# A change to a kernel

A Trainium2 kernel in Tile for eight cores. Each change is traced through the code before it is run; then its result is given, and at the end why.

## The inputs

From the reference program:

~~~python
D_MODEL = 1024
BATCH = 1
SEQ = 1024
DEPTH = 1
MIX_WIDTH = D_MODEL
C_CONV = MIX_WIDTH // 2
CONV_HEADS = 8
C_POOL = MIX_WIDTH - C_CONV
POOL_WINDOWS = (2, 4, 8, 16)
N_POOL_GROUPS = len(POOL_WINDOWS)
POOL_GROUP = C_POOL // N_POOL_GROUPS
CONV_K = 31
D_FF = ((8 * D_MODEL // 3 + 255) // 256) * 256
D_PLE = 256
EPS = 1e-6
kernel_name = "hybrid_conformer_conv_multiscale_pool_block"
_drawn_inputs = setup_float32
def setup_float32(seed: int = 0) -> dict:
    key = jax.random.key(0)
    ks = jax.random.split(key, 20)
    L, D = DEPTH, D_MODEL
    n = lambda k, shape, fan: jax.random.normal(k, shape, jnp.float32) * (fan ** -0.5)
    gain = lambda k, shape: 1.0 + 0.05 * jax.random.normal(k, shape, jnp.float32)
    return {
        "x": jax.random.normal(ks[0], (BATCH, SEQ, D), jnp.float32),
        "p": jax.random.normal(ks[1], (DEPTH, BATCH, SEQ, D_PLE), jnp.float32),
        "g_mix": gain(ks[2], (L, D)),
        "w_in": n(ks[3], (L, D, 2 * C_CONV + C_POOL), D),
        "conv_w": n(ks[4], (L, CONV_K, C_CONV), CONV_K),
        "conv_b": 0.02 * jax.random.normal(ks[5], (L, C_CONV), jnp.float32),
        "ln_g": gain(ks[6], (L, C_CONV)),
        "ln_b": 0.02 * jax.random.normal(ks[7], (L, C_CONV), jnp.float32),
        "pool_w": n(ks[8], (L, N_POOL_GROUPS, POOL_GROUP, POOL_GROUP), POOL_GROUP),
        "pool_scale": gain(ks[9], (L, C_POOL)),
        "w_out": n(ks[10], (L, MIX_WIDTH, D), MIX_WIDTH),
        "g_ffn": gain(ks[11], (L, D)),
        "w_gate_up": n(ks[12], (L, D, 2 * D_FF), D),
        "w_down": n(ks[13], (L, D_FF, D), D_FF),
        "g_ple_gate": gain(ks[14], (L, D)),
        "w_ple_gate": n(ks[15], (L, D, D), D),
        "w_ple_up": n(ks[16], (L, D_PLE, D), D_PLE),
        "g_ple_post": gain(ks[17], (L, D)),
        "g_final": gain(ks[18], (D,)),
    }
def setup_float32(seed=0):
    import zlib
    import numpy as np
    out = dict(_drawn_inputs(seed))
    spreads = {}
    factors = {'conv_b': 3.937, 'ln_b': 8.0, 'g_ple_gate': 8.0, 'g_ple_post': 3.139}
    for name, (base, spread) in spreads.items():
        noise = np.random.default_rng([zlib.crc32(name.encode()), seed]).standard_normal(out[name].shape)
        drawn = base * np.exp(spread * noise) if base else spread * noise
        out[name] = __import__('jax').numpy.asarray(drawn.astype(out[name].dtype))
    for name, factor in factors.items():
        out[name] = (out[name] * factor).astype(out[name].dtype)
    return out
def setup_inputs():
    return {k: jnp.asarray(v).astype(jnp.bfloat16) for k, v in setup_float32(0).items()}
~~~

## The kernel

This version passes the check below.

~~~python
import numpy as np
from concourse import mybir, bass
from concourse.libnrt import PhysicalAddress, get_dma_mask_from_physical, logical_to_physical_core_id
from concourse.masks import make_identity
AF = mybir.ActivationFunctionType
OP = mybir.AluOpType
BF = mybir.dt.bfloat16
F32 = mybir.dt.float32
EPS = 1e-6
FF = 1408
NP = 11
OWN_FIRST = 4
HU = 32
HV = 16
def input_shard_spec():
    return {
        "p": (None, None, ("core_a", "core_b", "hbm"), None),
        "w_down": (None, "hbm", None),
    }
def _inv_counts():
    c = np.zeros((8, 128, 512), np.float32)
    t = np.arange(128)
    for r in range(8):
        for g, w in enumerate((2, 4, 8, 16)):
            cnt = np.minimum(128 * r + t + 1, w).astype(np.float32)
            c[r, :, 128 * g:128 * (g + 1)] = (1.0 / cnt)[None, :]
    return c
def _halo_mask():
    m = np.ones((8, 32, 1), np.float32)
    m[0] = 0.0
    return m
def kernel(tc, ins, outs):
    nc = tc.nc
    V, S, G, T = nc.vector, nc.scalar, nc.gpsimd, nc.tensor
    out = outs[0]
    x = ins["x"]
    mtab = nc.inline_tensor(_halo_mask(), name="mtab")
    ctab = nc.inline_tensor(_inv_counts(), name="ctab")
    sync_info = mybir.DependencyInfo(mybir.DependencyClass.Sync, mybir.DependencyReason.DATA)
    ET = mybir.EngineType
    with tc.sbuf_pool(name="sb", bufs=1) as sb, \
            tc.tile_pool(name="ps", bufs=8, space=bass.MemoryType.PSUM) as pp, \
            tc.manual_schedule(engines={ET.PE, ET.DVE, ET.Activation, ET.Pool, ET.SP}):
        def bank(name, shape=(128, 512), dt=F32):
            return pp.tile(list(shape), dt, name=name, tag="bank")
        def st(shape, dt, name, **kw):
            return sb.tile(list(shape), dt, name=name, **kw)
        def load(o, i, eng=None):
            return (eng or nc.sync).dma_start(out=o, in_=i)
        def rows(ap):
            return ap.rearrange("(k p) f -> p k f", p=128)
        def mm(o, l, r, start, stop):
            T.matmul(o, l, r, start=start, stop=stop, skip_group_check=True)
        def addr(core):
            phys = logical_to_physical_core_id(core, 0, trn_type="TRN2")
            return phys, PhysicalAddress.from_phys(phys)
        def send(i, target, pairs):
            for arm in tc.SwitchCoreId([ET.Pool], n=128):
                r = arm.logical % 8
                to = target(r)
                if to is None:
                    continue
                me, _ = addr(arm.logical)
                phys, pa = addr(arm.logical - r + to)
                mask = 0xffff if phys // 2 == me // 2 else get_dma_mask_from_physical(me, phys)
                for dst, src in pairs:
                    cc.remote_dma(dst(r), src, remote_sem=cc.sems[i if isinstance(i, int) else i(r)], pid=pa.pnc, routing_id=pa.rid,
                                  dma_engine_mask=mask, local_sem=cc.sems[S_L])
                    sent[arm.logical] = sent.get(arm.logical, 0) + bin(mask).count("1")
        def incs(src_rank, dst_rank):
            return 16 if src_rank // 4 == dst_rank // 4 else 8
        xg = st((128, 2, 8, 128), BF, "xg")
        R2 = st((128, 2, 128), F32, "R2")
        recv = st((128, 1024), BF, "recv")
        fin = st((128, 2, 8, 512), BF, "fin")
        fr4 = st((128, 8), F32, "fr4")
        coll = tc.collective(replica_groups=[list(range(8))],
                             shared_outs=[xg[:], R2[:], recv[:], fin[:], fr4[:]], sems=11)
        cc = coll.__enter__()
        S_X, S_R, S_D, S_F, S_L = 0, 1, 2, 2, 10
        sent = {}
        wab2 = [st((128, 4, 1024), BF, f"wab{k}", tag="w12", bufs=4) for k in range(2)]
        wab = [wab2[k // 4][:, k % 4, :] for k in range(8)]
        load(wab[0], ins["w_in"][0, 0:128, 0:1024], S)
        gmr = st((8, 128), BF, "gmr")
        load(gmr[:], ins["g_mix"][0].rearrange("(k p) -> k p", p=128), S)
        sa = st((124, 128), BF, "sa")
        load(sa[:], ins["conv_w"][0].rearrange("j (c p) -> (j c) p", p=128), S)
        S.preload_act_table(AF.Silu)
        pid = nc.sync.partition_id()
        hb = pid % 2
        xr = st((128, 1024), BF, "xr")
        load(xr[:], x[0, bass.ds(pid * 128, 128), :])
        xh = st((HU, 1024), BF, "xh")
        load(xh[:], x[0, bass.ds((pid * 128 + 1024 - HU) % 1024, HU), :])
        wvv = st((128, 8, 512), BF, "wvv", tag="wv8")
        for k in range(1, 8):
            load(wab[k], ins["w_in"][0, 128 * k:128 * k + 128, 0:1024])
            if k == 3:
                mask = st((HU, 1), F32, "mask")
                load(mask[:], mtab[bass.ds(pid, 1), :, :].rearrange("o p c -> (o p) c"))
        convb = st((1, 512), BF, "convb")
        load(convb[:], ins["conv_b"][:, :])
        for c in range(2):
            load(wvv[:, 4 * c:4 * c + 4, :], rows(ins["w_in"][0, 512 * c:512 * c + 512, 1024:1536]))
        poolw = st((128, 4, 128), BF, "poolw")
        load(poolw[:], ins["pool_w"][0].rearrange("g c d -> c g d"))
        psb = st((128, 512), BF, "psb")
        load(psb[:], ins["pool_scale"][:, :].broadcast_to([128, 512]))
        sv = st((24, 128), BF, "sv")
        load(sv[0:4, :], ins["ln_g"][0].rearrange("(k p) -> k p", p=128))
        load(sv[4:8, :], ins["ln_b"][0].rearrange("(k p) -> k p", p=128))
        load(sv[8:16, :], ins["g_ffn"][0].rearrange("(k p) -> k p", p=128))
        load(sv[16:24, :], ins["g_ple_gate"][0].rearrange("(k p) -> k p", p=128))
        cons = st((128, 4, 128), F32, "cons")
        wout = st((128, 8, 1024), BF, "wout", tag="wo")
        for c in (1, 0):
            load(wout[:, 4 * c:4 * c + 4, :], rows(ins["w_out"][0, 512 * c:512 * c + 512, :]))
            if c:
                load(cons[:], ctab[bass.ds(pid, 1), :, :].rearrange("o p (g t) -> (o p) g t", g=4))
        wz = st((128, 512), BF, "wz")
        V.memset(wz[:], 0.0)
        ident = st((128, 128), BF, "ident")
        make_identity(nc, ident[:])
        nh = st((128, 2), F32, "nh")
        G.memset(nh[:], -0.5)
        onesf = st((128, 128), F32, "onesf")
        V.memset(onesf[:], 1.0)
        ones1 = st((1, 128), BF, "ones1")
        V.memset(ones1[:], 1.0)
        onesc = st((128, 1), BF, "onesc")
        V.memset(onesc[:], 1.0)
        hident = st((128, 128), BF, "hident")
        V.tensor_scalar(hident[:], ident[:], 0.5, None, OP.mult)
        ssx = st((128, 2), F32, "ssx")
        V.memset(ssx[:], 1.0)
        warm = bank("warm")
        pgm = bank("pgm", (128, 8), BF)
        psw = bank("psw", (128, 124), BF)
        for i in range(7):
            mm(warm[:], wz[:, 0:128], wz[:], True, True)
            if i == 4:
                T.transpose(pgm[:], gmr[:], ident[0:8, 0:8])
                T.transpose(psw[:], sa[:], ident[0:124, 0:124])
        def rsq(dst, src, scale, f=1.0, n=1):
            tmp = st((128, n), F32, f"rq_{dst.name}")
            V.tensor_scalar(tmp[:], src, scale / (f * f), EPS / (f * f), OP.mult, OP.add)
            G.tensor_tensor(dst[:], tmp[:], nh[:, 0:n], OP.pow)
        gm = st((128, 8), F32, "gm")
        V.tensor_copy(gm[:], pgm[:])
        wc2 = st((128, 124, 2), BF, "wc2")
        V.tensor_copy(wc2[:], psw[:, :, None].broadcast_to([128, 124, 2]))
        W = HU + 128
        hT = st((128, 8, W), BF, "hT")
        junk = st((128, 1024), BF, "junk")
        S.activation(junk[:], xr[:], AF.Square, accum_out=ssx[:, 0:1])
        pt = [bank(f"pt{q}", (128, 4, W), BF) for q in range(2)]
        for k in range(8):
            T.transpose(pt[k // 4][:, k % 4, HU:], xr[:, 128 * k:128 * k + 128], ident[:])
        for k in range(8):
            T.transpose(pt[k // 4][:, k % 4, 0:HU], xh[:, 128 * k:128 * k + 128], ident[0:HU, 0:HU])
        for k in range(4):
            V.tensor_scalar(hT[:, k, :], pt[0][:, k, :], gm[:, k:k + 1], None, OP.mult)
        for k in range(4, 8):
            S.activation(hT[:, k, :], pt[1][:, k - 4, :], AF.Copy, scale=gm[:, k:k + 1])
        S.activation(junk[0:HU, :], xh[:], AF.Square, accum_out=ssx[0:HU, 1:2])
        diag = st((128, 4, 31, 128), BF, "diag", tag="dg")
        wv = wc2[:].rearrange("p (j c) o -> p c j o", c=4)
        hi2 = hident[:].rearrange("p (m o) -> p m o", o=2)
        def dg(e, c, j0, j1):
            n = j1 - j0
            e.tensor_tensor(diag[:, c, j0:j1, :].rearrange("p j (m o) -> p j m o", o=2),
                            hi2[:, None, :, :].broadcast_to([128, n, 64, 2]),
                            wv[:, c, j0:j1, None, :].broadcast_to([128, n, 64, 2]), OP.mult)
        r1 = st((128, 2), F32, "r1")
        dg1 = st((128, 128), F32, "dg1")
        dgh = st((HU, HU), F32, "dgh")
        dg(G, 0, 24, 31)
        dg(V, 0, 0, 12)
        dg(V, 0, 12, 24)
        rsq(r1, ssx[:], 1.0 / 1024, n=2)
        dg(V, 1, 0, 12)
        V.tensor_scalar(dg1[:], ident[:], r1[:, 0:1], None, OP.mult)
        V.tensor_scalar(dgh[:], ident[0:HU, 0:HU], r1[0:HU, 1:2], mask[:, 0:1], OP.mult, OP.mult)
        dg(V, 1, 12, 24)
        for c in range(1, 4):
            dg(G, c, 24, 31)
        pb = [bank(f"pb{i}", (128, 2, W)) for i in range(2)]
        pa = [bank(f"pa{i}", (128, 2, W)) for i in range(2)]
        pR1 = bank("pR1", (128, W))
        R1 = st((128, W), F32, "R1")
        for k in range(8):
            for grp, off in ((pb, 512), (pa, 0)):
                for m in range(4):
                    mm(grp[m // 2][:, m % 2, :], wab[k][:, off + 128 * m:off + 128 * m + 128], hT[:, k, :], k == 0 and m % 2 == 0, k == 7)
            if k == 5:
                mm(pR1[:, HU:], onesf[:], dg1[:], True, True)
                mm(pR1[:, 0:HU], onesf[0:HU, :], dgh[:], False, True)
                S.activation(R1[:], pR1[:], AF.Copy)
        E = HV + 128
        u = st((128, 4, W), BF, "u")
        v = st((128, 4, E), BF, "v")
        tb = st((128, 4, W), BF, "tb")
        ar = st((128, 4, W), BF, "ar")
        R1b = R1[:, None, :].broadcast_to([128, 2, W])
        for i in range(2):
            sl = slice(2 * i, 2 * i + 2)
            V.tensor_tensor(tb[:, sl, :], pb[i][:], R1b, OP.mult)
            S.activation(tb[:, sl, :], tb[:, sl, :], AF.Tanh, scale=0.5)
            V.tensor_tensor(ar[:, sl, :], pa[i][:], R1b, OP.mult)
            V.scalar_tensor_tensor(u[:, sl, :], tb[:, sl, :], 1.0, ar[:, sl, :], OP.add, OP.mult)
        pv = [bank(f"pv{i}", (128, 2, E)) for i in range(2)]
        def v_mms(k0, k1):
            for k in range(k0, k1):
                for m in range(4):
                    mm(pv[m // 2][:, m % 2, :], wvv[:, k, 128 * m:128 * m + 128], hT[:, k, HU - HV:], k == 0 and m % 2 == 0, k == 7)
        v_mms(0, 4)
        py = [bank(f"py{i}", (128, 256)) for i in range(2)]
        bst = st((128, 2, 6), F32, "bst")
        mixT = st((128, 8, 128), BF, "mixT")
        def conv(c):
            p = py[c // 2]
            if c % 2 == 0:
                mm(p[:], ones1[:], convb[:, 128 * c:128 * c + 256], True, False)
            for j in range(31):
                mm(p[:, 128 * (c % 2):128 * (c % 2) + 128], u[:, c, j + 2:j + 130], diag[:, c, j, :], False, j == 30)
            if c % 2 == 1:
                V.bn_stats(bst[:, c // 2, :], p[:])
        conv(0)
        v_mms(4, 8)
        dg(V, 2, 0, 12)
        pw = st((128, 4, 128), BF, "pw")
        V.tensor_tensor(pw[:], poolw[:], psb[:].rearrange("p (g d) -> p g d", g=4), OP.mult)
        for i in range(2):
            V.tensor_tensor(v[:, 2 * i:2 * i + 2, :], pv[i][:], R1[:, None, HU - HV:].broadcast_to([128, 2, E]), OP.mult)
        dg(V, 2, 12, 24)
        s2 = st((128, 4, E), BF, "s2")
        s4 = st((128, 3, E), BF, "s4")
        V.tensor_tensor(s2[:, :, 1:E], v[:, :, 1:E], v[:, :, 0:E - 1], OP.add)
        V.tensor_tensor(s4[:, :, 3:E], s2[:, 1:4, 3:E], s2[:, 1:4, 1:E - 2], OP.add)
        conv(1)
        dg(V, 3, 0, 12)
        dg(V, 3, 12, 24)
        chunks = [(0, 3), (3, 6), (6, 9), (9, 11)]
        wgu = []
        def load_gu(ci):
            a, b = chunks[ci]
            w = (b - a) * 128
            wgu.append(st((128, 2, 8, w), BF, f"wgu{a}", tag="w12", bufs=4))
            return [load(wgu[ci][:, s], rows(ins["w_gate_up"][0, :, bass.ds(hb * FF + (s * 2816 + a * 128), w)])) for s in range(2)]
        load_gu(0)
        load_gu(1)
        conv(2)
        psv = bank("psv", (128, 24), BF)
        T.transpose(psv[:], sv[:], ident[0:24, 0:24])
        cols = st((128, 24), F32, "cols")
        S.activation(cols[:], psv[:], AF.Copy)
        pq = bank("pq", (128, 4, 128))
        pq2 = bank("pq2", (128, 4, 128))
        first = True
        for g, srcs in ((0, [s2[:, 0, HV:]]), (1, [s4[:, 0, HV:]]),
                        (2, [s4[:, 1, HV - 4 * i:E - 4 * i] for i in range(2)]),
                        (3, [s4[:, 2, HV - 4 * i:E - 4 * i] for i in range(4)])):
            for i, s in enumerate(srcs):
                mm(pq[:, g, :], pw[:, g, :], s, first, i == len(srcs) - 1)
                first = False
            mm(pq2[:, g, :], pw[:, g, :], v[:, g, HV:], g == 0, True)
        qt = st((128, 4, 128), F32, "qt")
        V.tensor_tensor(qt[:], pq[:], cons[:], OP.mult)
        V.tensor_tensor(mixT[:, 4:8, :], qt[:], pq2[:], OP.subtract)
        conv(3)
        LG, LB, GF, GP = 0, 4, 8, 16
        mv = st((128, 2), F32, "mv")
        V.bn_aggr(mv[:], bst[:])
        rl = st((128, 1), F32, "rl")
        rsq(rl, mv[:, 1:2], 1.0)
        po = [bank(f"po{i}", (128, 2, 128)) for i in range(4)]
        for m in range(8):
            mm(po[m // 2][:, m % 2, :], xr[:, 128 * m:128 * m + 128], ident[:], m % 2 == 0, False)
        yn = st((128, 512), BF, "yn")
        za = st((128, 2, 128), BF, "za")
        pyt = [bank(f"pyt{i}", (128, 2, 128), BF) for i in range(2)]
        def q_part(k):
            for m in range(8):
                mm(po[m // 2][:, m % 2, :], wout[:, k, 128 * m:128 * m + 128], mixT[:, k, :], False, False)
        def yn_t(i):
            V.tensor_scalar(yn[:, 256 * i:256 * i + 256], py[i][:], mv[:, 0:1], rl[:, 0:1], OP.subtract, OP.mult)
            for c in range(2):
                T.transpose(pyt[i][:, c, :], yn[:, 256 * i + 128 * c:256 * i + 128 * c + 128], ident[:])
        for k in range(4, 7):
            q_part(k)
        yn_t(0)
        q_part(7)
        yn_t(1)
        for c in range(2):
            S.activation(mixT[:, c, :], pyt[0][:, c, :], AF.Silu, scale=cols[:, LG + c:LG + c + 1], bias=cols[:, LB + c:LB + c + 1])
        for c in range(2):
            V.tensor_scalar(za[:, c, :], pyt[1][:, c, :], cols[:, LG + 2 + c:LG + 3 + c], cols[:, LB + 2 + c:LB + 3 + c], OP.mult, OP.add)
        S.activation(mixT[:, 2:4, :], za[:], AF.Silu)
        for k in range(2):
            q_part(k)
        for i in range(4):
            for k in range(2, 4):
                for m in range(2 * i, 2 * i + 2):
                    mm(po[i][:, m % 2, :], wout[:, k, 128 * m:128 * m + 128], mixT[:, k, :], False, k == 3)
        x1 = st((128, 8, 128), BF, "x1")
        sq = st((128, 8, 128), BF, "sq")
        for i in range(4):
            for m in range(2 * i, 2 * i + 2):
                g = cols[:, GF + m:GF + m + 1]
                if i % 2 == 0:
                    V.tensor_scalar(xg[:, 0, m, :], po[i][:, m % 2, :], g, None, OP.mult)
                else:
                    xgcp = S.activation(xg[:, 0, m, :], po[i][:, m % 2, :], AF.Copy, scale=g)
        pair = lambda r: r ^ 1
        send(S_X, pair, [(lambda r: xg[:, 1], xg[:, 0])])
        for i in (1, 3, 0, 2):
            S.activation(sq[:, 2 * i:2 * i + 2, :], po[i][:], AF.Square)
        for i in (0, 2, 1, 3):
            V.tensor_copy(x1[:, 2 * i:2 * i + 2, :], po[i][:])
        def gu_mm(i, s, half, ps):
            ci = next(c for c, (a, b) in enumerate(chunks) if a <= i < b)
            a = chunks[ci][0]
            for k in range(8):
                lhs = wgu[ci][:, s, k, 128 * (i - a):128 * (i - a) + 128]
                if half is None:
                    mm(ps[:, s, :, :], lhs, xg[:, :, k, :], k == 0 and s == 0, k == 7)
                else:
                    mm(ps[:, s, half, :], lhs, xg[:, half, k, :], k == 0 and s == 0 and half == 0, k == 7)
        act = st((128, NP, 2, 128), BF, "act")
        gub = {}
        for i in range(OWN_FIRST):
            gub[i] = bank(f"gu{i}", (128, 2, 2, 128))
            gu_mm(i, 0, 0, gub[i])
            if i == 3:
                pR = bank("pR", (128, 128))
                mm(pR[:], onesf[:], dg2[:], True, True)
                r2cp = V.tensor_copy(R2[:, 0, :], pR[:])
                send(S_R, pair, [(lambda r: R2[:, 1], R2[:, 0])])
            gu_mm(i, 1, 0, gub[i])
            if i == 1:
                pss = bank("pss", (128, 1))
                for k in range(8):
                    mm(pss[:], sq[:, k, :], onesc[:], k == 0, k == 7)
                r2 = st((128, 1), F32, "r2")
                rsq(r2, pss[:], 1.0 / 1024)
                dg2 = st((128, 128), F32, "dg2")
                V.tensor_scalar(dg2[:], ident[:], r2[:, 0:1], None, OP.mult)
        def gate_load(ld, ins):
            tc.add_manual_dep(ld.ins, ins.ins.name, sync_info, reason="leave the queues free for the pair exchange")
        gate_load(load_gu(2)[0], xgcp)
        gated = load_gu(3)
        gate_load(gated[0], r2cp)
        wpg = st((128, 8, 1024), BF, "wpg", tag="wo")
        wpl = [load(wpg[:, 4 * c:4 * c + 4, :], rows(ins["w_ple_gate"][0, 512 * c:512 * c + 512, :])) for c in range(2)]
        wdn = st((128, NP, 1024), BF, "wdn", tag="dg")
        for a, b in ((0, 4), (4, 8), (8, 11)):
            load(wdn[:, a:b, :], rows(ins["w_down"][0, 128 * a:128 * b, :]))
        prow = st((128, 256), BF, "prow")
        load(prow[:], ins["p"][0, 0])
        wpu = st((128, 2, 1024), BF, "wpu", tag="wv8")
        load(wpu[:], rows(ins["w_ple_up"][0]))
        gpost = st((128, 1024), BF, "gpost")
        load(gpost[:], ins["g_ple_post"][:, :].broadcast_to([128, 1024]))
        gfin = st((128, 1024), BF, "gfin")
        load(gfin[:], ins["g_final"].rearrange("(o f) -> o f", o=1).broadcast_to([128, 1024]))
        cc.wait_inc(cc.sems[S_X], 16, acquire=[xg[:, 1]])
        cc.wait_inc(cc.sems[S_R], 16, acquire=[R2[:, 1]])
        R2b = R2[:].rearrange("p h t -> p (h t)")[:, None, :].broadcast_to([128, 2, 256])
        for i in range(NP):
            if i in gub:
                ps = gub[i]
                for s in range(2):
                    gu_mm(i, s, 1, ps)
            else:
                ps = bank(f"gu{i}", (128, 2, 2, 128))
                for s in range(2):
                    gu_mm(i, s, None, ps)
            t = st((128, 2, 256), BF, "gut", tag="gut", bufs=3)
            V.tensor_tensor(t[:], ps[:].rearrange("p s h t -> p s (h t)"), R2b, OP.mult)
            sg = st((128, 256), BF, "sg", tag="sg", bufs=3)
            S.activation(sg[:], t[:, 0, :], AF.Silu)
            V.tensor_tensor(act[:, i].rearrange("p h t -> p (h t)"), sg[:], t[:, 1, :], OP.mult)
            if i >= 7:
                for k in range(2 * (i - 7), 2 * (i - 7) + 2):
                    V.tensor_scalar(wpg[:, k, :], wpg[:, k, :], cols[:, GP + k:GP + k + 1], None, OP.mult)
        snd = st((128, 1024), BF, "snd")
        pd = [bank(f"pd{i}") for i in range(2)]
        for k in range(NP):
            for i in range(2):
                mm(pd[i][:], act[:, k, 1, :], wdn[:, k, 512 * i:512 * i + 512], k == 0, k == NP - 1)
        V.tensor_copy(snd[:, 0:512], pd[0][:])
        S.activation(snd[:, 512:1024], pd[1][:], AF.Copy)
        send(S_D, pair, [(lambda r: recv[:], snd[:])])
        ppT = bank("ppT", (128, 2, 128), BF)
        for k in range(2):
            T.transpose(ppT[:, k, :], prow[:, 128 * k:128 * k + 128], ident[:])
        pT = st((128, 2, 128), BF, "pT")
        V.tensor_copy(pT[:], ppT[:])
        p2s = [(0, 512), (512, 768), (768, 1024)]
        p2 = [bank(f"p2{i}", (128, b - a)) for i, (a, b) in enumerate(p2s)]
        for k in range(4):
            mm(p2[0][:], act[:, k, 0, :], wdn[:, k, 0:512], k == 0, False)
        pe = [bank(f"pe{i}") for i in range(2)]
        for i in range(2):
            for k in range(2):
                mm(pe[i][:], pT[:, k, :], wpu[:, k, 512 * i:512 * i + 512], k == 0, k == 1)
        sse = st((128, 2), F32, "sse")
        for i in range(2):
            S.activation(junk[:, 0:512], pe[i][:], AF.Square, accum_out=sse[:, i:i + 1])
        sse1 = st((128, 1), F32, "sse1")
        V.tensor_tensor(sse1[:], sse[:, 0:1], sse[:, 1:2], OP.add)
        re = st((128, 1), F32, "re")
        rsq(re, sse1[:], 1.0 / 1024, f=0.5)
        e = st((128, 1024), BF, "e")
        for i in range(2):
            V.scalar_tensor_tensor(e[:, 512 * i:512 * i + 512], pe[i][:], re[:, 0:1], gpost[:, 512 * i:512 * i + 512], OP.mult, OP.mult)
        for k in range(4, NP):
            mm(p2[0][:], act[:, k, 0, :], wdn[:, k, 0:512], False, False)
        x2r = st((128, 1024), BF, "x2r")
        x2T = st((128, 8, 128), BF, "x2T")
        ss2 = st((128, 3), F32, "ss2")
        ce = st((128, 1024), F32, "ce")
        cc.wait_inc(cc.sems[S_D], 16, acquire=[recv[:]])
        def residual(i):
            a, b = p2s[i]
            for m in range(a // 128, b // 128):
                mm(p2[i][:, 128 * m - a:128 * m - a + 128], x1[:, m, :], ident[:], False, False)
            mm(p2[i][:], ident[:], recv[:, a:b], False, True)
        residual(0)
        V.tensor_copy(x2r[:, 0:512], p2[0][:])
        S.activation(junk[:, 0:512], p2[0][:], AF.Square, accum_out=ss2[:, 0:1])
        V.tensor_tensor(ce[:, 0:512], e[:, 0:512], p2[0][:], OP.add)
        px = [bank(f"px{i}", (128, 4, 128), BF) for i in range(2)]
        for k in range(NP):
            mm(p2[1][:], act[:, k, 0, :], wdn[:, k, 512:768], k == 0, False)
        residual(1)
        for m in range(4):
            T.transpose(px[0][:, m, :], x2r[:, 128 * m:128 * m + 128], ident[:])
        S.activation(x2T[:, 0:4, :], px[0][:], AF.Copy)
        V.tensor_copy(x2r[:, 512:768], p2[1][:])
        S.activation(junk[:, 512:768], p2[1][:], AF.Square, accum_out=ss2[:, 1:2])
        V.tensor_tensor(ce[:, 512:768], e[:, 512:768], p2[1][:], OP.add)
        for k in range(NP):
            mm(p2[2][:], act[:, k, 0, :], wdn[:, k, 768:1024], k == 0, False)
        residual(2)
        for m in range(2):
            T.transpose(px[1][:, m, :], x2r[:, 512 + 128 * m:512 + 128 * m + 128], ident[:])
        V.tensor_copy(x2T[:, 4:6, :], px[1][:, 0:2, :])
        S.activation(x2r[:, 768:1024], p2[2][:], AF.Copy)
        pg = [bank(f"pg{i}", (128, b - a)) for i, (a, b) in enumerate(p2s)]
        def gate(i, k0, k1):
            a, b = p2s[i]
            for k in range(k0, k1):
                mm(pg[i][:], x2T[:, k, :], wpg[:, k, a:b], k == 0, k == 7)
        gate(0, 0, 4)
        for m in range(2, 4):
            T.transpose(px[1][:, m, :], x2r[:, 512 + 128 * m:512 + 128 * m + 128], ident[:])
        V.tensor_copy(x2T[:, 6:8, :], px[1][:, 2:4, :])
        S.activation(junk[:, 768:1024], p2[2][:], AF.Square, accum_out=ss2[:, 2:3])
        gate(0, 4, 8)
        gate(1, 0, 8)
        gate(2, 0, 8)
        ss2s = st((128, 1), F32, "ss2s")
        V.tensor_reduce(ss2s[:], ss2[:], mybir.AxisListType.X, OP.add)
        r3 = st((128, 1), F32, "r3")
        rsq(r3, ss2s[:], 1.0 / 1024, f=0.5)
        V.tensor_tensor(ce[:, 768:1024], e[:, 768:1024], p2[2][:], OP.add)
        x3 = st((128, 1024), F32, "x3")
        x3g = st((128, 1024), BF, "x3g")
        th = st((128, 1024), BF, "th")
        ob = st((128, 1024), BF, "ob")
        ss4 = st((128, 4), F32, "ss4")
        def qs(q):
            return slice(256 * q, 256 * q + 256)
        def tanh(q):
            src = pg[0][:, 256 * q:256 * q + 256] if q < 2 else pg[q - 1][:]
            S.activation(th[:, qs(q)], src, AF.Tanh, scale=r3[:, 0:1])
        def gate_e(q):
            V.tensor_tensor(th[:, qs(q)], th[:, qs(q)], e[:, qs(q)], OP.mult)
        def add(q):
            V.tensor_tensor(x3[:, qs(q)], th[:, qs(q)], ce[:, qs(q)], OP.add)
        def square(q):
            S.activation(junk[:, qs(q)], x3[:, qs(q)], AF.Square, accum_out=ss4[:, q:q + 1])
        def scale_g(e_, a, b):
            e_.tensor_tensor(x3g[:, a:b], x3[:, a:b], gfin[:, a:b], OP.mult)
        root = lambda r: 0 if r else None
        sem = lambda r: S_F + r
        tanh(0)
        tanh(1)
        gate_e(0)
        gate_e(1)
        add(0)
        add(1)
        scale_g(G, 0, 256)
        scale_g(G, 256, 512)
        send(sem, root, [(lambda r: fin[:, 0, r, :], x3g[:, 0:512])])
        tanh(2)
        square(0)
        gate_e(2)
        add(2)
        scale_g(G, 512, 768)
        tanh(3)
        square(1)
        square(2)
        gate_e(3)
        add(3)
        square(3)
        scale_g(V, 768, 1024)
        ss4s = st((128, 1), F32, "ss4s")
        V.tensor_reduce(ss4s[:], ss4[:], mybir.AxisListType.X, OP.add)
        r4 = st((128, 1), F32, "r4")
        send(sem, root, [(lambda r: fin[:, 1, r, :], x3g[:, 512:1024])])
        rsq(r4, ss4s[:], 1.0 / 1024)
        send(sem, root, [(lambda r: fr4[:, r:r + 1], r4[:])])
        V.tensor_scalar(ob[:], x3g[:], r4[:, 0:1], None, OP.mult)
        for arm in tc.SwitchCoreId([ET.Pool], n=128):
            cc.wait_inc(cc.sems[S_L], sent[arm.logical], block_collective=True,
                        acquire_for_writing=[xg[:, 0], R2[:, 0], snd[:], x3g[:], r4[:]])
            if arm.logical % 8 == 0:
                for r in range(1, 8):
                    cc.wait_inc(cc.sems[S_F + r], 3 * incs(r, 0), acquire=[fin[:, 0, r, :], fin[:, 1, r, :], fr4[:, r:r + 1]])
        coll.__exit__(None, None, None)
        osb = st((128, 8, 1024), BF, "osb", tag="dg")
        pall = nc.partition_id()
        with tc.If(pall == 0):
            load(out[0, 0:128, :], ob[:])
            for r in (1, 3, 5, 4, 7, 2, 6):
                V.tensor_scalar(osb[:, r, :].rearrange("p (c f) -> p c f", c=2), fin[:, :, r, :], fr4[:, r:r + 1], None, OP.mult)
                load(out[0, 128 * r:128 * r + 128, :], osb[:, r, :])
~~~

## The check

Each version is built for the chip and then run in the instruction-level simulator with its race detector on. The run must end, and the outputs must be finite and agree with the reference within bounds. A version can fail by a data race, a semaphore race, a deadlock, NaN or inf, wrong values, a read of memory that it has not written, or a refusal by the build. The simulator fills memory that was never written with NaN and refuses most reads of bytes that still belong to an earlier tile. Tile gives a tile its slot at its first write; tiles of one tag take their slots in the order in which the code first writes them, while other ready work may be reordered; a deadlock over slots is found when the kernel is built.

## Change 1, to the kernel above

~~~diff
--- before.py
+++ after.py
@@ -145,7 +145,7 @@
         def rsq(dst, src, scale, f=1.0, n=1):
             tmp = st((128, n), F32, f"rq_{dst.name}")
             V.tensor_scalar(tmp[:], src, scale / (f * f), EPS / (f * f), OP.mult, OP.add)
-            G.tensor_tensor(dst[:], tmp[:], nh[:, 0:n], OP.pow)
+            G.scalar_tensor_tensor(dst[:], tmp[:], 0.0, nh[:, 0:n], OP.add, OP.pow)
         gm = st((128, 8), F32, "gm")
         V.tensor_copy(gm[:], pgm[:])
         wc2 = st((128, 124, 2), BF, "wc2")
~~~

### Trace

1. The diff has one hunk, inside `rsq`. `G.tensor_tensor(dst[:], tmp[:], nh[:, 0:n], OP.pow)` becomes `G.scalar_tensor_tensor(dst[:], tmp[:], 0.0, nh[:, 0:n], OP.add, OP.pow)`. The engine stays GpSimd. It touches `tmp` (`rq_<name>`), `nh` and `dst`, all in pool `sb`. No PSUM bank, semaphore, tag or shape changes; the opcode does, and an immediate 0.0 is added.

2. The calls of `rsq`, in order:
- `rsq(r1, ssx[:], 1.0 / 1024, n=2)`: `dst` [128,2].
- `rsq(rl, mv[:, 1:2], 1.0)`.
- `rsq(r2, pss[:], 1.0 / 1024)`.
- `rsq(re, sse1[:], 1.0 / 1024, f=0.5)`.
- `rsq(r3, ss2s[:], 1.0 / 1024, f=0.5)`.
- `rsq(r4, ss4s[:], 1.0 / 1024)`.
The last five have n = 1. Six instructions change opcode.

3. Does the value change? The operand order is fixed by the kernel's own use, `V.scalar_tensor_tensor(u[:, sl, :], tb[:, sl, :], 1.0, ar[:, sl, :], OP.add, OP.mult)`, which forms (tanh + 1) · a. The new line forms (`tmp` + 0.0) pow `nh`. `G.memset(nh[:], -0.5)` sets the exponent. With a mean square of 1 and f = 1, `tmp` = 1 + 1e-6 and the result is about 1.0 either way. Adding zero is exact in fp32, so an executed instruction gives the old numbers.

4. Can the base be zero or negative? `tmp` is `src` · scale/f² + EPS/f², with `src` a sum of squares or a variance. Rows 32 to 127 of `ssx[:, 1]` are not touched by `accum_out=ssx[0:HU, 1:2]`; `V.memset(ssx[:], 1.0)` leaves 1.0 there, and `tmp` = 1/1024 + 1e-6. Every base is positive, which rules out NaN from this line.

5. Who writes the bytes read? `tmp[:]` is written whole by the `V.tensor_scalar` on the line above. `nh` is [128,2] and is set before the first call; `nh[:, 0:2]` and `nh[:, 0:1]` lie inside it. Shapes match: [128,n] for both inputs and the output.

6. Does GpSimd meet PSUM? In the third call `src` is `pss`, a bank, but only `V.tensor_scalar(tmp[:], src, ...)` reads it. The GpSimd instruction sees `tmp`, `nh` and `dst`, all made by `st`, so all in SBUF. The memory of each operand is legal.

7. Ordering. The reads and writes are the same tiles as before: VectorE writes `tmp`, GpSimd reads it and writes `dst`, VectorE or ScalarE reads `dst` as a pointer scalar (`r1[:, 0:1]`, `scale=r3[:, 0:1]`). Tile derives these waits from the accesses. The GpSimd neighbours are `dg(G, 0, 24, 31)` before the first call and the `send` of `r4[:]` after the last; both are tracked by tile, and each partition of `nh` is written and read by the same Q7 core. No wait is removed, and the counts `16` and `3 * incs(r, 0)` do not depend on this line.

8. Is the instruction itself legal on GpSimd? It is a fused form: two tensor streams, one scalar and two chained ALU operations. The Trainium skill, "DVE: scalar operands, raw-bit mode, write accounting and state across instructions", gives the VectorE program room for eight chained stages, two tensor streams and three scalars, in which this form fits. The Trainium skill, "GPSIMD Engine Reference", describes dispatch through a table of Q7 kernels by opcode, and names `tensor_tensor`, `tensor_copy`, `memset`, `iota`, partition reduction and DMA work; `scalar_tensor_tensor` is not among them. The Trainium skill, "VectorE: DVE Perf Modes", names `scalar_tensor_tensor` among the Vector instructions that the back end checks. In the kernel both other uses of it start with `V.`.

9. A second question sits in the same line: `OP.pow` moves from the only operation of a `tensor_tensor` to the second slot of the fused form. Whether that slot takes `pow` the Trainium skill does not say. Either point would stop the build at the first call, `rsq(r1, ...)`, before anything is simulated. Neither is stated outright, so the step stays short of certainty: the evidence is an opcode documented only for VectorE, now issued on GpSimd, with `pow` in a new position.

10. Weighing. Values, initialisation, operand memory and ordering close in steps 3 to 7, so a race, NaN, wrong values or an unwritten read are unlikely. The one open point is legality, and it is met at build time on every schedule. If the build accepts the opcode, the version should pass with identical results. The forecast is that the build refuses `G.scalar_tensor_tensor` with `OP.add, OP.pow` as an instruction that GpSimd does not offer.

Verdict before the run: the build refuses it (chance of passing: 22 in 100).

### Result

The version was refused by the build.

~~~text
ValueError: I-226: Engine Pool is invalid for TensorScalarPtr instruction. Must be DVE. A scalar_tensor_tensor runs only on the Vector engine (DVE), and the compiler refuses the program. Use nc.vector.scalar_tensor_tensor
~~~

## Why change 1 failed

Another version passed the same check. Against the failing version (the hunks that bear on the fault; 5 others are left out):

~~~diff
--- before.py
+++ after.py
@@ -118,34 +143,10 @@
             load(wout[:, 4 * c:4 * c + 4, :], rows(ins["w_out"][0, 512 * c:512 * c + 512, :]))
             if c:
                 load(cons[:], ctab[bass.ds(pid, 1), :, :].rearrange("o p (g t) -> (o p) g t", g=4))
-        wz = st((128, 512), BF, "wz")
-        V.memset(wz[:], 0.0)
-        ident = st((128, 128), BF, "ident")
-        make_identity(nc, ident[:])
-        nh = st((128, 2), F32, "nh")
-        G.memset(nh[:], -0.5)
-        onesf = st((128, 128), F32, "onesf")
-        V.memset(onesf[:], 1.0)
-        ones1 = st((1, 128), BF, "ones1")
-        V.memset(ones1[:], 1.0)
-        onesc = st((128, 1), BF, "onesc")
-        V.memset(onesc[:], 1.0)
-        hident = st((128, 128), BF, "hident")
-        V.tensor_scalar(hident[:], ident[:], 0.5, None, OP.mult)
-        ssx = st((128, 2), F32, "ssx")
-        V.memset(ssx[:], 1.0)
-        warm = bank("warm")
-        pgm = bank("pgm", (128, 8), BF)
-        psw = bank("psw", (128, 124), BF)
-        for i in range(7):
-            mm(warm[:], wz[:, 0:128], wz[:], True, True)
-            if i == 4:
-                T.transpose(pgm[:], gmr[:], ident[0:8, 0:8])
-                T.transpose(psw[:], sa[:], ident[0:124, 0:124])
         def rsq(dst, src, scale, f=1.0, n=1):
             tmp = st((128, n), F32, f"rq_{dst.name}")
             V.tensor_scalar(tmp[:], src, scale / (f * f), EPS / (f * f), OP.mult, OP.add)
-            G.scalar_tensor_tensor(dst[:], tmp[:], 0.0, nh[:, 0:n], OP.add, OP.pow)
+            G.tensor_tensor(dst[:], tmp[:], nh[:, 0:n], OP.pow)
         gm = st((128, 8), F32, "gm")
         V.tensor_copy(gm[:], pgm[:])
         wc2 = st((128, 124, 2), BF, "wc2")
~~~

The build stops on the one changed line, `G.scalar_tensor_tensor(dst[:], tmp[:], 0.0, nh[:, 0:n], OP.add, OP.pow)` in `rsq`. `G` is `nc.gpsimd`, the engine the message calls Pool. The deciding rule comes from the message: `scalar_tensor_tensor` is a TensorScalarPtr instruction and runs only on the Vector engine.

All six calls of `rsq` emit the refused instruction. The message names only I-226, likely the first call, `rsq(r1, ssx[:], 1.0 / 1024, n=2)`. The operands are not blamed: `tmp`, `nh` and `dst` lie in SBUF, and the fault is the pairing of opcode and engine. The original kernel also uses `scalar_tensor_tensor`, for `u` and for `e`, but both lines start with `V.`, the engine that the message allows.

The passing version restores `G.tensor_tensor(dst[:], tmp[:], nh[:, 0:n], OP.pow)`. The same hunk also takes out the block of constants and warm-up matmuls, and the hunks that would show its new place are not printed. The message does not blame that block, and the kernel printed above passes with it where it stood. The restored line is the cure: the exponent -0.5 is applied to the same `tmp`, and the dropped addition of 0.0 altered no value. The other route that the message names, `nc.vector.scalar_tensor_tensor`, was not run with `OP.pow`.

On a chip. The build refuses this version, so no program exists and nothing reaches a chip.

The trace in hindsight. Step 8 decided it: it set the fused two-tensor, one-scalar form against the operations documented for GpSimd and noted that both other uses start with `V.`. Step 8 rested on an inference from the documented operations, as step 9 admits; the message settles that doubt and states the rule. The second doubt of step 9, `OP.pow` in the second slot, stays open: the message blames the engine alone, and the passing version has no such form, so it is not run.

To carry over. When a change swaps the opcode of a GpSimd instruction, check that the new opcode exists on that engine before tracing values or ordering. `scalar_tensor_tensor` builds only on the Vector engine, even where all operands are in SBUF and the arithmetic is unchanged.
